# A change to a kernel

A Trainium2 kernel in raw Bass for eight cores. Each change is traced through the code before it is run; then its result is given, and at the end why.

## The inputs

From the reference program:

~~~python
D_MODEL = 1024
BATCH = 1
SEQ = 1024
DEPTH = 1
N_META = 16
D_RNN = 1280
LRU_BLOCKS = 10
LRU_BLOCK = D_RNN // LRU_BLOCKS
CONV_WIDTH = 4
LRU_C = 8.0
N_HEADS = 8
HEAD_DIM = 128
KV_RANK = 256
IDX_HEADS = 8
IDX_DIM = 64
TOPK_MAX = 256
Q_BLOCK = 128
D_FF = 4 * D_MODEL
DEEPNORM_ALPHA = (2.0 * DEPTH) ** 0.25
DEEPNORM_BETA = (8.0 * DEPTH) ** -0.25
LN_EPS = 1e-5
NEG_INF = -1e30
IN_SPLITS = (D_RNN, D_RNN, N_HEADS * HEAD_DIM, KV_RANK, IDX_HEADS * IDX_DIM, IDX_DIM, IDX_HEADS, D_MODEL, D_MODEL)
D_IN = sum(IN_SPLITS)
kernel_name = "hybrid_rglru_dsa_gated_deepnorm"
_drawn_inputs = setup_inputs
def setup_inputs(seed: int = 0) -> dict:
    key = jax.random.key(seed)
    ks = jax.random.split(key, 32)
    f32 = jnp.float32
    def nrm(k, shape, scale):
        return jax.random.normal(k, shape, f32) * scale
    u = jax.random.uniform(ks[10], (DEPTH, D_RNN), f32, 0.9, 0.999)
    a0 = u ** (1.0 / LRU_C)
    lam = jnp.log(a0) - jnp.log1p(-a0)
    return {
        "x": nrm(ks[0], (BATCH, SEQ, D_MODEL), 1.0),
        "meta_tokens": nrm(ks[1], (N_META, D_MODEL), 1.0),
        "ln_in_g": 1.0 + nrm(ks[2], (D_MODEL,), 0.02),
        "ln_in_b": nrm(ks[3], (D_MODEL,), 0.02),
        "w_in": nrm(ks[4], (DEPTH, D_MODEL, D_IN), D_MODEL ** -0.5),
        "conv_w": nrm(ks[5], (DEPTH, CONV_WIDTH, D_RNN), CONV_WIDTH ** -0.5),
        "conv_b": nrm(ks[6], (DEPTH, D_RNN), 0.02),
        "w_rg_a": nrm(ks[7], (DEPTH, LRU_BLOCKS, LRU_BLOCK, LRU_BLOCK), LRU_BLOCK ** -0.5),
        "b_rg_a": nrm(ks[8], (DEPTH, D_RNN), 0.02),
        "w_rg_x": nrm(ks[9], (DEPTH, LRU_BLOCKS, LRU_BLOCK, LRU_BLOCK), LRU_BLOCK ** -0.5),
        "b_rg_x": nrm(ks[11], (DEPTH, D_RNN), 0.02),
        "lru_lambda": lam,
        "kv_norm_g": 1.0 + nrm(ks[12], (DEPTH, KV_RANK), 0.02),
        "w_uk": nrm(ks[13], (DEPTH, N_HEADS, KV_RANK, HEAD_DIM), KV_RANK ** -0.5),
        "w_uv": nrm(ks[14], (DEPTH, N_HEADS, KV_RANK, HEAD_DIM), KV_RANK ** -0.5),
        "w_branch_a": nrm(ks[15], (DEPTH, D_RNN, D_MODEL), D_RNN ** -0.5),
        "w_branch_b": nrm(ks[16], (DEPTH, N_HEADS * HEAD_DIM, D_MODEL), (N_HEADS * HEAD_DIM) ** -0.5),
        "w_out": nrm(ks[17], (DEPTH, D_MODEL, D_MODEL), D_MODEL ** -0.5 * DEEPNORM_BETA),
        "ln1_g": 1.0 + nrm(ks[18], (DEPTH, D_MODEL), 0.02),
        "ln1_b": nrm(ks[19], (DEPTH, D_MODEL), 0.02),
        "w_up": nrm(ks[20], (DEPTH, D_MODEL, D_FF), D_MODEL ** -0.5),
        "b_up": nrm(ks[21], (DEPTH, D_FF), 0.02),
        "w_down": nrm(ks[22], (DEPTH, D_FF, D_MODEL), D_FF ** -0.5 * DEEPNORM_BETA),
        "b_down": nrm(ks[23], (DEPTH, D_MODEL), 0.02),
        "ln2_g": 1.0 + nrm(ks[24], (DEPTH, D_MODEL), 0.02),
        "ln2_b": nrm(ks[25], (DEPTH, D_MODEL), 0.02),
    }
def setup_inputs(seed=0):
    import zlib
    import numpy as np
    out = dict(_drawn_inputs(seed))
    spreads = {}
    factors = {'meta_tokens': 3.285,
     'conv_b': 2.818,
     'b_rg_a': 200.0,
     'b_rg_x': 64.0,
     'kv_norm_g': 8.0,
     'ln1_g': 2.785,
     'ln1_b': 2.688,
     'b_up': 4.592,
     'b_down': 19.037,
     'ln2_g': 23.186,
     'ln2_b': 22.849,
     'w_rg_a': 3.266}
    for name, (base, spread) in spreads.items():
        noise = np.random.default_rng([zlib.crc32(name.encode()), seed]).standard_normal(out[name].shape)
        drawn = base * np.exp(spread * noise) if base else spread * noise
        out[name] = __import__('jax').numpy.asarray(drawn.astype(out[name].dtype))
    for name, factor in factors.items():
        out[name] = (out[name] * factor).astype(out[name].dtype)
    return out
~~~

## The kernel

This version passes the check below. Parts that the changes do not touch are left out, as marked.

~~~python
from contextlib import ExitStack
import concourse.bass as bass
from concourse import mybir
F32 = mybir.dt.float32
F32R = mybir.dt.float32r
I32 = mybir.dt.int32
BF16 = mybir.dt.bfloat16
ALU = mybir.AluOpType
ACT = mybir.ActivationFunctionType
CORES = 8
P = 128
D = 1024
KC = D // P
S = 1024
META = 16
T = S + META
NT = S // P
OWN = P // CORES
D_RNN = 1280
NB = D_RNN // P
HEADS = 8
RANK = 256
RC = RANK // P
IDX_HEADS = 8
IDX_DIM = 64
N_KV = RANK + IDX_DIM + IDX_HEADS
TOPK = 256
D_FF = 4096
HALF = 512
BIAS_ROWS = (D_FF + D) // HALF
EPS = 1e-5
NEG = -1e30
ALPHA = 2.0 ** 0.25
SCALE = float(P) ** -0.5
IDX_SCALE = IDX_HEADS ** -0.5 * IDX_DIM ** -0.5
THIRD = 348
TP = 3 * THIRD
PAD = 3
PASSES = ((0, 0), (0, 1), (1, 0))
N_IN = NT + 2
ROWS = [P, META] + [P] * NT
COLS = [0, 0] + [META + P * i for i in range(NT)]
LEAD = 2
CHUNKS = NT + 1
KEYS = [META + P * (k + 1) for k in range(NT)]
UNIT = 2048
GATE_AT = KC * P
UNITS = [("qidx", i, UNIT) for i in range(2)] + [("kv", i, KC // 2 * N_KV) for i in range(2)]
UNITS += [("lru", b, (KC * P if b < NB else 0) + (2 * P if b >= 2 else 0)) for b in range(NB + 2)]
FIRST_TAIL = len(UNITS)
UNITS += [("q", i, UNIT) for i in range(4)] + [("g", i, UNIT) for i in range(2)] + [("uk", 0, UNIT)]
# ... lines 52 to 55 left out
NU = len(UNITS)
UNIT_OF = {(name, i): u for u, (name, i, _) in enumerate(UNITS)}
RING = 3
HT_SLOTS = 5
SLOTS = 2 * RING + HT_SLOTS
TAIL_SLOTS = list(range(2 * RING, SLOTS)) + [(FIRST_TAIL + n) % RING + RING * h for n in range(RING) for h in range(2)]
SLOT = [u % RING if u < FIRST_TAIL else TAIL_SLOTS[(u - FIRST_TAIL) % SLOTS] for u in range(NU)]
LRU_SPLIT = KC * P
IS_SPLIT = [not (name == "lru" and i >= NB) for name, i, _ in UNITS[:FIRST_TAIL]]
POOL_LOW = [u in (0, 2, 4) for u in range(FIRST_TAIL)]
ACC_UNITS = {"q0": ("q", 0, 2), "q1": ("q", 2, 2), "g0": ("g", 0, 2), "g1": ("g", 2, 2), "g2": ("g", 4, 1),
# ... lines 67 to 69 left out
def acc(name):
    return [("acc", name, i) for i in range(ACC_UNITS[name][2])]
def prob_rounds(k):
    chunks = list(range(1, k + 2)) + [0]
    return [chunks[c:c + 4] for c in range(0, len(chunks), 4)]
def tail_jobs():
    jobs = acc("q0") + acc("q1") + acc("g0") + [("turn", "q", m) for m in range(2)]
    jobs += [("turn", "c", m) for m in range(5)]
    jobs += [("turn", "absorb", m) for m in range(4)] + acc("g1") + [("turn", "g", 0)] + acc("g2")
    jobs += [("turn", "g", 1)] + [("turn", "g", 2)]
    fill = acc("ga0") + acc("ga1") + acc("ba") + acc("gb0") + acc("gb1")
    for s in range(NT + 2):
        jobs += [("score", s, 0)] if s < NT else []
        jobs += [fill.pop(0)] if fill else []
        if 1 <= s <= NT:
            jobs += [("turn", "prob", (s - 1, n)) for n in range(len(prob_rounds(s - 1)))]
            jobs += [fill.pop(0)] if fill else []
            jobs += [("weigh", s - 1, 0)]
        if s >= 2:
            jobs += [("turn", "o", s - 2)]
    jobs += fill + [("turn", "expand", m) for m in range(2)] + acc("bb") + [("turn", "mixed", m) for m in range(2)]
    jobs += acc("wo") + [("turn", "x1", m) for m in range(2)]
    for t in range(8):
        jobs += acc(f"up{t}") + ([("turn", "ff", t - 1)] if t else [])
    return jobs + [("turn", "ff", 7)] + acc("dn")
JOBS = tail_jobs()
ROUNDS = [j[1:] for j in JOBS if j[0] == "turn"]
ROUND_OF = [sum(j[0] == "turn" for j in JOBS[:n]) for n in range(len(JOBS))]
ACCS = []
for _j in JOBS:
    if _j[0] == "acc" and _j[1] not in ACCS:
        ACCS.append(_j[1])
ACC_BANKS = {}
for _n in ACCS:
    ACC_BANKS[_n] = (6, 7) if _n in ("ba", "bb", "wo", "dn") else (6 + int(_n[-1]) % 2,)
ACC_BY_ACT = [n for n in ACCS if n[0] in "qg"]
ACC_BY_DVE = [n for n in ACCS if n[0] not in "qg"]
def score_pieces(k):
    n = TP if k == NT - 1 else KEYS[k]
    pieces = -(-n // HALF)
    return pieces, n // pieces
def key_chunk(j):
    return (0, META) if j == 0 else (META + P * (j - 1), P)
def f32(ap):
    return ap.bitcast(F32)
def r32(ap):
    return ap.bitcast(F32R)
def refine_rsqrt(dve, var, sd, rs, tmp):
    dve.reciprocal(rs, sd)
    dve.drain()
    dve.scalar_tensor_tensor(out=tmp, in0=rs, scalar=rs, in1=var, op0=ALU.mult, op1=ALU.mult)
    dve.drain()
    dve.tensor_scalar(tmp, tmp, -0.5, 1.5, ALU.mult, ALU.add)
    dve.drain()
    dve.tensor_tensor(rs, rs, tmp, ALU.mult)
    dve.drain()
PARAMS = ("conv0", "conv1", "conv2", "conv3", "conv_b", "b_a", "b_x", "lam")
STEPS = NB + 3
EARLY_CHUNKS = 2
EARLY_JOBS = {NB: (0,), NB + 1: (1, 2), NB + 2: (3,)}
BITS = [(0, 0), (3, 0), (4, 0)] + [(2, 0)] * (NB - 3) + [(2, 3), (1, 3), (1, 0)]
def build_program(nc, io):
    es = ExitStack()
    def sb(name, shape, dt=F32):
        return es.enter_context(nc.sbuf_tensor(name, shape, dt))
    def sem(name):
        return nc.alloc_semaphore(name=name)
    ident = sb("ident", [P, P])
    unit_row = sb("unit_row", [P, NT, HEADS, OWN], BF16)
    par = sb("par", [P, len(PARAMS), NB])
    rate = sb("rate", [P, NB])
    lam_tmp = sb("lam_tmp", [P, 6, NB])
    lam_unit = sb("lam_unit", [P, NB], I32)
    core_id = sb("core_id", [1, 1], I32)
    qpos = sb("qpos", [P, 1])
    widx = sb("widx", [P, IDX_HEADS])
    eps = sb("eps", [P, 1])
    warm = sb("warm", [P, 1])
    zeros = sb("zeros", [P, KC, TP - T])
    stats = sb("stats", [P, N_IN, 2, 6])
    mv = sb("mv", [P, N_IN + 2, 2])
    var, sd, scale, tmp = (sb(n, [P, N_IN + 2]) for n in ("var", "sd", "scale", "tmp"))
    k_stats = sb("k_stats", [P, 6])
    k_mv = sb("k_mv", [P, CHUNKS, 2])
    c_ms = sb("c_ms", [P, CHUNKS])
    kv_sd = sb("kv_sd", [P, CHUNKS, 2])
    kv_rs = sb("kv_rs", [P, CHUNKS, 2])
    top, att_bias, total, inv = (sb(n, [P, NT]) for n in ("top", "att_bias", "total", "inv"))
    sel = {n: sb("sel_" + n, [P, 1], I32 if n in ("found", "bit", "cand", "neg", "more") else F32)
           for n in ("count", "rank", "rank_neg", "sign", "thr", "left", "found", "bit", "cand", "neg", "more")}
    h_own = sb("h_own", [P, D])
    maskb = sb("maskb", [P, TP], BF16)
    def region(name, columns):
        at = -(-nc.sbuf_base // 32) * 32
        sb(name, [P, columns])
        return at
    def at_columns(name, base, first, columns, dt=F32):
        return nc.alloc_sbuf_tensor_at(name, [P, columns], dt, offset=base + 4 * first)[:, :]
    B = PAD + TP + 1
    own_at = region("own_region", 2 * D)
    hTo = [at_columns(f"hTo{p}", own_at, D * p, D, F32R).rearrange("p (c n) -> p c n", c=KC) for p in range(2)]
    hTo_whole = at_columns("hTo_whole", own_at, 0, D).rearrange("p (c n) -> p c n", c=KC)
    ring_at = region("ring_region", 2 * RING * UNIT)
    select_at = region("select_region", T + T // 2)
    ctok_at = region("ctok_region", CHUNKS * RANK)
    hsel_at = region("hsel_region", NB * P)
    ht = region("ht_region", 2 * KC * TP)
    work = region("work_region", 13 * B)
    land = [at_columns(f"land{s}", ring_at, UNIT * s, UNIT) for s in range(2 * RING)]
    land += [at_columns(f"land{2 * RING + s}", ht, UNIT * s, UNIT) for s in range(HT_SLOTS)]
    slot_low = [at_columns(f"slot_low{s}", ring_at, UNIT * s, UNIT, F32R) for s in range(RING)]
    slot_high = [at_columns(f"slot_high{s}", ring_at, UNIT * (RING + s), UNIT, F32R) for s in range(RING)]
    ctok = at_columns("ctok", ctok_at, 0, CHUNKS * RANK).rearrange("p (j r) -> p j r", j=CHUNKS)
    hsel = at_columns("hsel", hsel_at, 0, NB * P).rearrange("p (b n) -> p b n", b=NB)
    hT = [t.rearrange("p (c t) -> p c t", c=KC) for t in (
        at_columns(f"hT{p}", ht, KC * TP * p, KC * TP, F32R) for p in range(2))]
# ... lines 186 to 234 left out
    ps = es.enter_context(nc.psum_tensor("ps", [P, 8, HALF], F32))
    def turned_input(n):
        return ps[:, 2 * (n % 2):2 * (n % 2) + 2, :].rearrange("p b (c n) -> p (b c) n", c=4)[:, :, 0:ROWS[n]]
    ps_qidx = ps[:, 6, :]
    ps_key = ps[:, 7, :]
    def ps_kv(j):
        return ps[0:key_chunk(j)[1], 4 + j % 2, :]
    ps_x = ps[:, 0:3, 0:THIRD]
    ps_gate = ps[:, 3:6, 0:THIRD]
    def thirds(ap):
        return ap.rearrange("p (c n) -> p c n", c=3)
    def ps_turn(m):
        return ps[:, 3 + m % 2, :]
    def ps_score(k):
        n, w = score_pieces(k)
        return ps[:, 0:n, 0:w]
# ... lines 251 to 266 left out
    cbias_ready, logits, relu_ready, summed = (sem(n) for n in ("cbias_ready", "logits", "relu_ready", "summed"))
    (x_done, x_evicted, conv_done, r_done, r_ready, i_done, i_ready, x_gated, decayed,
     folded, root_ready, driven, selected) = (sem(n) for n in (
         "x_done", "x_evicted", "conv_done", "r_done", "r_ready", "i_done", "i_ready", "x_gated", "decayed", "folded", "root_ready", "driven", "selected"))
    mask_ready, own_whole = sem("mask_ready"), sem("own_whole")
    acc_by_act, acc_by_dve, turned, t_evicted, g_folded = (sem(n) for n in (
# ... lines 273 to 278 left out
    def loads_of(u):
        return SLOT[:u + 1].count(SLOT[u])
    def uses_of(u):
        return sum(name != "lru" for name, _, _ in UNITS[:u + 1])
    def wait_slot(eng, u):
        before = [v for v in range(u) if SLOT[v] == SLOT[u] or (SLOT[u] < 2 * RING and v < FIRST_TAIL
                                                                and SLOT[v] == SLOT[u] - RING)]
        if not before and SLOT[u] >= RING:
            eng.wait_ge(x_done, NB)
        elif before and UNITS[before[-1]][0] == "lru":
            b = UNITS[before[-1]][1]
            eng.wait_ge(*((x_done, b + 1) if b < 2 else (i_done, b - 1)))
        elif before:
            eng.wait_ge(u_used, uses_of(before[-1]))
    def wait_low(eng, u):
        count = sum(IS_SPLIT[v] and POOL_LOW[v] == POOL_LOW[u] for v in range(u + 1))
        eng.wait_ge(u_low_pool if POOL_LOW[u] else u_low_dve, count)
    def raw(u):
        return land[SLOT[u]][:, 0:UNITS[u][2]]
    def split_columns(u):
        return LRU_SPLIT if UNITS[u][0] == "lru" else UNITS[u][2]
    def high(u):
        return slot_high[SLOT[u]][:, 0:split_columns(u)]
    def low(u):
        return slot_low[SLOT[u]][:, 0:split_columns(u)]
    def wait_loaded(eng, u):
        eng.wait_ge(u_loaded[SLOT[u]], 16 * loads_of(u))
    def split_high(act, u):
        wait_loaded(act, u)
        act.activation(high(u), raw(u)[:, 0:split_columns(u)], ACT.Copy).then_inc(u_high, 1)
    def split_low(eng, u):
        eng.wait_ge(u_high, sum(IS_SPLIT[:u + 1]))
        eng.tensor_tensor(low(u), raw(u)[:, 0:split_columns(u)], f32(high(u)), ALU.subtract).then_inc(
            u_low_pool if POOL_LOW[u] else u_low_dve, 1)
    def unit(name, i):
        u = UNIT_OF[name, i]
        return high(u), low(u)
    def wait_round(eng, m):
        if ROUNDS[m][0] == "g":
            eng.wait_ge(g_folded, sum(kind == "g" for kind, _ in ROUNDS[:m + 1]))
        else:
            eng.wait_ge(t_evicted, sum(kind != "g" for kind, _ in ROUNDS[:m + 1]))
    def own_columns(ap):
        return ap.rearrange("p (k j) -> p k j", j=OWN)
    def round_parts(m):
        kind, n = ROUNDS[m]
        bank = ps_turn(m)
# ... lines 326 to 337 left out
        if kind == "prob":
# ... lines 339 to 342 left out
            if full:
                js = slice(full[0], full[-1] + 1)
                out.append((four[:, 0:len(full), :], into[:, js, :]))
            if 0 in chunks:
                out.append((four[0:META, len(full), :], into[0:META, 0, :]))
            return out
        if kind == "o":
# ... lines 350 to 353 left out
    def c_chunks(n):
        return [j for j in (2 * n, 2 * n + 1) if j < CHUNKS]
    def g_blocks(n):
        return range(4 * n, min(4 * n + 4, NB))
    def last_prob(k):
        return max(m for m, (kind, n) in enumerate(ROUNDS) if kind == "prob" and n[0] == k)
    def round_of_o(k):
        return ROUNDS.index(("o", k))
    def last_round(kind):
        return max(m for m, r in enumerate(ROUNDS) if r[0] == kind)
    def acc_end(name):
        family, first, n = ACC_UNITS[name]
        return uses_of(UNIT_OF[family, first + n - 1])
    def wait_acc_read(pe, name):
        if name in ACC_BY_ACT:
            pe.wait_ge(acc_by_act, ACC_BY_ACT.index(name) + 1)
        else:
            pe.wait_ge(acc_by_dve, ACC_BY_DVE.index(name) + 1)
# ... lines 372 to 374 left out
        def load_unit(u):
            wait_slot(sp, u)
            sp.dma_start(raw(u), io["weights"][u, :, 0:UNITS[u][2]]).then_inc(u_loaded[SLOT[u]], 16)
# ... lines 378 to 413 left out
    def _(act):
        def root(n):
            rows = slice(0, ROWS[n])
            act.wait_ge(var_ready, n + 1)
            act.activation(sd[rows, n:n + 1], var[rows, n:n + 1], ACT.Sqrt).then_inc(sd_ready, 1)
        def input_high(n):
            act.wait_ge(h_turned, n + 1)
            if n == 1:
                act.wait_ge(zeroed, 1)
            dst = hTo[0][:, :, :] if n == 0 else hT[0][:, :, COLS[n]:COLS[n] + ROWS[n]]
            act.activation(dst, turned_input(n), ACT.Copy).then_inc(h_high, 1)
        def kv_squares(j):
            n = key_chunk(j)[1]
            act.wait_ge(kv_done, j + 1)
            if j >= 1:
                act.wait_ge(kv_squared, j)
            act.activation(sq_out[0:n, :], ps_kv(j)[:, 0:RANK], ACT.Square, scale=RANK ** -0.5,
                           accum_out=c_ms[0:n, j:j + 1]).then_inc(kv_squared, 1)
        def kv_roots(j):
            n = key_chunk(j)[1]
            act.wait_ge(kv_squared, j + 1)
            act.wait_ge(kv_var, j + 1)
            act.activation(kv_sd[0:n, j, 0:1], c_ms[0:n, j:j + 1], ACT.Sqrt, bias=eps[0:n, :])
            act.activation(kv_sd[0:n, j, 1:2], k_mv[0:n, j, 1:2], ACT.Sqrt, bias=eps[0:n, :]).then_inc(kv_sd_ready, 1)
        def key_high(j):
            at, n = key_chunk(j)
            act.wait_ge(k_turned, j + 3)
            act.activation(kT2[0][:, at:at + n], ps_key[:, 0:n], ACT.Copy).then_inc(k_high, 1)
        def query_high():
            act.wait_ge(u_used, uses_of(UNIT_OF["qidx", 1]))
            act.activation(r32(q_tok[:, :, 0:IDX_DIM]), ps_qidx.rearrange("p (h n) -> p h n", h=IDX_HEADS),
                           ACT.Copy).then_inc(qidx_high, 1)
        def query_stack(m):
            act.wait_ge(k_turned, m + 1)
            act.activation(qs[:, 4 * m:4 * m + 4, :], ps_key.rearrange("p (h n) -> p h n", n=P),
                           ACT.Copy).then_inc(qs_ready, 1)
# ... lines 450 to 475 left out
        for h in range(IDX_HEADS):
# ... lines 477 to 482 left out
            act.activation(relu[h % 2][:, 2 * THIRD:T], ps[:, 5, 0:T - 2 * THIRD], ACT.Relu).then_inc(relu_ready, 1)
        def tail_job(n):
            kind, name, i = JOBS[n]
            m = ROUND_OF[n]
            if kind == "acc" and i == ACC_UNITS[name][2] - 1 and name in ACC_BY_ACT:
                act.wait_ge(u_used, acc_end(name))
                t, src, by = int(name[-1]), ps[:, ACC_BANKS[name][0], :], 1.0
                if name[0] == "q":
                    dst, func = q_own[:, HALF * t:HALF * t + HALF], ACT.Copy
                elif name[:2] == "ga":
                    dst, func, by = tanh_a[:, HALF * t:HALF * t + HALF], ACT.Tanh, 0.5
                elif name[:2] == "gb":
                    dst, func, by = tanh_b[:, HALF * t:HALF * t + HALF], ACT.Tanh, 0.5
                else:
                    w = min(HALF, D_RNN - HALF * t)
                    dst, func, src = g_own[:, 0:w], ACT.Gelu_apprx_tanh, src[:, 0:w]
                    if t >= 1:
                        act.wait_ge(turned, ROUNDS.index(("g", t - 1)) + 1)
                act.activation(dst, src, func, scale=by).then_inc(acc_by_act, 1)
            elif kind == "turn":
                if name != "g":
                    act.wait_ge(turned, m + 1)
                    if name == "c" and i == 0:
                        act.wait_ge(selected, NB)
                    if name == "prob" and i[0] >= 2 and i[1] == 0:
                        act.wait_ge(weighed, i[0] - 1)
                    func = ACT.Square if name == "ff" else ACT.Copy
                    for src, dst in round_parts(m):
                        last = act.activation(dst, src, func, scale=0.5 if name == "mixed" else 1.0)
                    last.then_inc(t_evicted, 1)
                if name == "mixed" and i == 1:
                    act.wait_ge(mixed_ready, 2)
                    act.dma_start(mlp_bias[0:BIAS_ROWS, :], io["mlp_bias"]).then_inc(late_loaded["mlp_bias"], 16)
                    for const, dst in (("ln1_g", ln1_g), ("ln1_b", ln1_b)):
                        act.dma_start(dst, io[const].partition_broadcast(P)).then_inc(late_loaded[const], 16)
            elif kind == "score":
                k = name
                pieces, w = score_pieces(k)
                act.wait_ge(biased, k + 1)
                if k >= 2:
                    act.wait_ge(turned, last_prob(k - 2) + 1)
                act.activation(prob[k % 2][:, 0:pieces * w].rearrange("p (c n) -> p c n", c=pieces), ps_score(k),
                               ACT.Exp, bias=att_bias[:, k:k + 1], scale=SCALE,
                               accum_out=total[:, k:k + 1]).then_inc(exped, 1)
            elif kind == "weigh":
                k = name
                act.wait_ge(weighed, k + 1)
                act.wait_ge(inv_ready, k + 1)
                if k >= 1:
                    act.wait_ge(turned, round_of_o(k - 1) + 1)
                act.activation(o_row, ps_weigh, ACT.Copy, scale=inv[:, k:k + 1]).then_inc(o_ready, 1)
            if kind == "acc" and i == ACC_UNITS[name][2] - 1 and name in ("wo", "dn"):
                v = 1 if name == "wo" else 2
                act.activation(warm[:, :], eps[:, :], ACT.Sqrt)
                act.wait_ge(var1, v)
                act.activation(sd[:, N_IN + v - 1:N_IN + v], var[:, N_IN + v - 1:N_IN + v], ACT.Sqrt).then_inc(sd1, 1)
        def column(name, b):
            return par[:, PARAMS.index(name), b:b + 1]
        for b in range(STEPS):
            gr, gi = b - 2, b - 3
            if 1 <= b <= NB:
                act.wait_ge(x_done, b)
                if b >= 2:
                    act.wait_ge(conv_done, b - 1)
                else:
                    act.wait_ge(summed, IDX_HEADS)
                    act.wait_ge(par_loaded, 16)
                act.activation(thirds(x_pad[:, PAD:PAD + TP]), ps_x, ACT.Copy)
                if b >= 4:
                    act.wait_ge(x_gated, b - 3)
                act.activation(thirds(conv[(b - 1) % 3]), ps_x, ACT.Identity, bias=column("conv_b", b - 1),
                               scale=column("conv3", b - 1)).then_inc(x_evicted, 1)
            if gi >= 0:
                act.wait_ge(i_done, gi + 1)
                if gi >= 1:
                    act.wait_ge(driven, gi)
                act.activation(thirds(i_gate), ps_gate, ACT.Tanh, bias=column("b_x", gi), scale=0.5).then_inc(i_ready, 1)
                act.wait_ge(folded, gi + 1)
                act.activation(th, th, ACT.Sqrt, scale=-0.25).then_inc(root_ready, 1)
            if b == STEPS - 1:
                tail_job(0)
                tail_job(1)
            if b + 2 < NB:
                split_high(act, UNIT_OF["lru", b + 2])
            if 0 <= gr < NB:
                act.wait_ge(r_done, gr + 1)
                if gr == 0:
                    act.wait_ge(rate_ready, 1)
                act.drain()
                act.activation(thirds(r_gate), ps_gate, ACT.Tanh, bias=column("b_a", gr), scale=0.5).then_inc(r_ready, 1)
                act.drain()
                if gr >= 1:
                    act.wait_ge(selected, gr)
                half = rate[:, gr:gr + 1]
                act.activation(a_dec, r_gate, ACT.Exp, scale=half, bias=half)
                act.activation(th, r_gate, ACT.Tanh, scale=half, bias=half)
                act.drain()
                act.activation(hid, a_dec, ACT.Square).then_inc(decayed, 1)
            if b == 1:
                act.wait_ge(lam_neg, 1)
                act.activation(lam_tmp[:, 1, :], lam_tmp[:, 0, :], ACT.Exp).then_inc(lam_exp, 1)
                act.wait_ge(lam_plus, 1)
                act.activation(lam_tmp[:, 3, :], lam_tmp[:, 2, :], ACT.Ln).then_inc(lam_log, 1)
        for n in range(2, len(JOBS)):
            tail_job(n)
        for e in range(2):
            half = slice(HALF * e, HALF * e + HALF)
            act.wait_ge(x1_ready, 3 + e)
            act.dma_start(io["out"][:, half], x1[:, half]).then_inc(stored, 16)
    @block.vector
    def _(dve):
        dve.memset(eps[:, :], EPS).then_inc(eps_ready, 1)
        dve.memset(zeros[:, :, :], 0.0)
        dve.drain()
        for p in range(2):
            last = dve.tensor_copy(hT[p][:, :, T:TP], zeros[:, :, :])
        last.then_inc(zeroed, 1)
        dve.memset(ctok[:, 0, :], 0.0)
        dve.memset(maskb[:, T:TP], NEG)
        def statistics(n):
            rows = slice(0, ROWS[n])
            dve.wait_ge(x_loaded[n], 16)
            for c in range(2):
                dve.bn_stats(stats[rows, n, c, :], xin[n][rows, HALF * c:HALF * c + HALF])
            dve.drain()
            dve.bn_aggr(mv[rows, n, :], stats[rows, n, :, :])
            dve.drain()
            dve.tensor_tensor(var[rows, n:n + 1], mv[rows, n, 1:2], eps[rows, :], ALU.add).then_inc(var_ready, 1)
        def normalise(n):
            rows, c = slice(0, ROWS[n]), slice(n, n + 1)
            if n == 0:
                dve.wait_ge(gain_loaded, 16)
                dve.wait_ge(shift_loaded, 16)
            dve.scalar_tensor_tensor(out=xin[n][rows, :], in0=xin[n][rows, :], scalar=mv[rows, n, 0:1],
                                     in1=gain[rows, :], op0=ALU.subtract, op1=ALU.mult)
            dve.wait_ge(sd_ready, n + 1)
            refine_rsqrt(dve, var[rows, c], sd[rows, c], scale[rows, c], tmp[rows, c])
            out = h_own[:, :] if n == 0 else xin[n][rows, :]
            dve.scalar_tensor_tensor(out=out, in0=xin[n][rows, :], scalar=scale[rows, c], in1=shift_in[rows, :],
                                     op0=ALU.mult, op1=ALU.add).then_inc(h_ready, 1)
        def input_low(n):
            dve.wait_ge(h_high, n + 1)
            cols = slice(COLS[n], COLS[n] + ROWS[n])
            hi, lo = (hTo[p][:, :, :] if n == 0 else hT[p][:, :, cols] for p in range(2))
            dve.tensor_tensor(lo, turned_input(n), f32(hi), ALU.subtract).then_inc(h_low, 1)
        def query_low():
            dve.wait_ge(qidx_high, 1)
            dve.tensor_tensor(r32(q_tok[:, :, IDX_DIM:P]), ps_qidx.rearrange("p (h n) -> p h n", h=IDX_HEADS),
                              q_tok[:, :, 0:IDX_DIM], ALU.subtract).then_inc(qidx_low, 1)
        def key_statistics(j):
            n = key_chunk(j)[1]
            dve.wait_ge(kv_squared, j + 1)
            dve.bn_stats(k_stats[0:n, :], ps_kv(j)[:, RANK:RANK + IDX_DIM])
            dve.drain()
            dve.bn_aggr(k_mv[0:n, j, :], k_stats[0:n, :]).then_inc(kv_var, 1)
        def key_norm(j):
            n = key_chunk(j)[1]
            dve.wait_ge(kv_sd_ready, j + 1)
# ... lines 641 to 653 left out
        def key_low(j):
            at, n = key_chunk(j)
            dve.wait_ge(k_high, j + 1)
            dve.tensor_tensor(kT2[1][:, at:at + n], ps_key[:, 0:n], f32(kT2[0][:, at:at + n]),
                              ALU.subtract).then_inc(k_low, 1)
# ... lines 659 to 696 left out
        def select_setup():
            dve.tensor_scalar(junk, scores, 0.0, 0.0, ALU.is_ge, ALU.add, accum_out=sel["count"][:, :])
            dve.memset(sel["rank_neg"][:, :], float(T - TOPK + 1))
            dve.memset(sel["rank"][:, :], float(TOPK))
            dve.memset(sel["found"][:, :], 0)
            dve.memset(sel["bit"][:, :], 1 << 30)
            dve.drain()
            dve.tensor_scalar(sel["neg"][:, :], sel["count"][:, :], float(TOPK), None, ALU.is_lt)
            dve.tensor_scalar(sel["sign"][:, :], sel["count"][:, :], float(TOPK), None, ALU.is_ge)
            dve.drain()
            dve.copy_predicated(sel["rank"][:, :], sel["neg"][:, :], sel["rank_neg"][:, :])
            dve.tensor_scalar(sel["sign"][:, :], sel["sign"][:, :], 2.0, -1.0, ALU.mult, ALU.add)
            dve.drain()
            dve.tensor_scalar(scores, scores, sel["sign"][:, 0:1], None, ALU.mult)
            dve.drain()
        def select_bit():
            dve.tensor_tensor(sel["cand"][:, :], sel["found"][:, :], sel["bit"][:, :], ALU.bitwise_or)
            dve.drain()
            dve.tensor_scalar(junk, scores, f32(sel["cand"][:, 0:1]), 0.0, ALU.is_ge, ALU.add,
                              accum_out=sel["count"][:, :])
            dve.tensor_scalar(sel["bit"][:, :], sel["bit"][:, :], 1, None, ALU.logical_shift_right)
            dve.drain()
            dve.tensor_tensor(sel["more"][:, :], sel["count"][:, :], sel["rank"][:, :], ALU.is_ge)
            dve.drain()
            dve.copy_predicated(sel["found"][:, :], sel["more"][:, :], sel["cand"][:, :])
            dve.drain()
# ... lines 723 to 732 left out
        def mask_ties():
            dve.tensor_tensor_scan(order, equal, equal, 0.0, ALU.add, ALU.max)
            dve.drain()
            dve.scalar_tensor_tensor(out=equal, in0=order, scalar=sel["left"][:, 0:1], in1=equal, op0=ALU.is_le,
                                     op1=ALU.mult)
            dve.drain()
        def mask_write():
            dve.tensor_tensor(order, above, equal, ALU.add)
            dve.drain()
            dve.tensor_scalar(order, order, -1.0, -NEG, ALU.add, ALU.mult)
            dve.drain()
            dve.tensor_tensor(maskb[:, 0:T], order, maskb[:, 0:T], ALU.min).then_inc(mask_ready, 1)
        def column(name, b):
            return par[:, PARAMS.index(name), b:b + 1]
        dve.wait_ge(core_loaded, 16)
        core = dve.value_load(core_id[0:1, 0:1], min_val=0, max_val=CORES - 1)
# ... lines 749 to 756 left out
        def recur(g):
            dve.wait_ge(i_ready, g + 1)
            dve.scalar_tensor_tensor(out=i_gate, in0=i_gate, scalar=1.0, in1=conv[g % 3], op0=ALU.add,
                                     op1=ALU.mult).then_inc(x_gated, 1)
            dve.drain()
            dve.wait_ge(root_ready, g + 1)
            dve.tensor_tensor(th, th, i_gate, ALU.mult).then_inc(driven, 1)
            dve.drain()
            dve.tensor_tensor_scan(hid, a_dec, th, 0.0, ALU.mult, ALU.add)
            dve.drain()
            state = hid[:, META:T].rearrange("p (k c j) -> p k c j", k=NT, c=CORES)
            dve.tensor_copy(own_columns(hsel[:, g, :]), state[:, :, bass.ds(core, 1), :].rearrange(
                "p k c j -> p k (c j)")).then_inc(selected, 1)
# ... lines 770 to 787 left out
        def two_banks(ap):
            return ap.rearrange("p (b n) -> p b n", b=2)
        def tail_job(n):
            kind, name, i = JOBS[n]
            m = ROUND_OF[n]
            if kind == "acc" and i == ACC_UNITS[name][2] - 1 and name in ACC_BY_DVE:
                dve.wait_ge(u_used, acc_end(name))
                banks = ps[:, ACC_BANKS[name][0]:ACC_BANKS[name][-1] + 1, :]
                if name == "ba":
                    dve.wait_ge(acc_by_act, ACC_BY_ACT.index("ga1") + 1)
                    dve.scalar_tensor_tensor(out=two_banks(y_a), in0=two_banks(tanh_a), scalar=1.0, in1=banks, op0=ALU.add,
                                             op1=ALU.mult).then_inc(acc_by_dve, 1)
                elif name == "bb":
                    dve.wait_ge(acc_by_act, ACC_BY_ACT.index("gb1") + 1)
                    for e in range(2):
                        half = slice(HALF * e, HALF * e + HALF)
                        last = dve.scalar_tensor_tensor(out=mixed[:, half], in0=tanh_b[:, half], scalar=1.0,
                                                        in1=banks[:, e, :], op0=ALU.add, op1=ALU.mult)
                        if e == 1:
                            last.then_inc(acc_by_dve, 1)
                        dve.drain()
                        dve.tensor_tensor(mixed[:, half], mixed[:, half], y_a[:, half], ALU.add).then_inc(mixed_ready, 1)
                elif name == "wo":
                    dve.scalar_tensor_tensor(out=two_banks(res), in0=two_banks(h_own[:, :]), scalar=ALPHA, in1=banks,
                                             op0=ALU.mult, op1=ALU.add).then_inc(acc_by_dve, 1)
                    dve.drain()
                    finish_norm(0, res, ("ln1_g", ln1_g), ("ln1_b", ln1_b), x1)
                elif name == "dn":
                    dve.scalar_tensor_tensor(out=two_banks(res), in0=two_banks(x1), scalar=ALPHA, in1=banks,
                                             op0=ALU.mult, op1=ALU.add).then_inc(acc_by_dve, 1)
                    dve.drain()
                    finish_norm(1, res, ("ln2_g", ln2_g), ("ln2_b", ln2_b), x1)
                else:
                    t = int(name[2:])
                    if t >= 2:
                        dve.wait_ge(turned, ROUNDS.index(("ff", t - 2)) + 1)
                    dve.tensor_scalar(ff[t % 2], banks[:, 0, :], 0.0, None, ALU.max).then_inc(acc_by_dve, 1)
            elif kind == "turn":
                if name == "g":
                    dve.wait_ge(turned, m + 1)
                    bl = g_blocks(i)
                    own = hsel[:, bl[0]:bl[-1] + 1, :]
                    src = ps_turn(m).rearrange("p (c n) -> p c n", n=P)[:, 0:len(bl), :]
                    dve.tensor_tensor(own, src, own, ALU.mult).then_inc(g_folded, 1)
                elif name == "c" and i == 0:
                    dve.tensor_copy(cT[:, :, T:TP], zeros[:, 0:RC, :]).then_inc(zeroed, 1)
            elif kind == "score":
                k = name
                dve.wait_ge(scored, k + 1)
                dve.tensor_reduce(top[:, k:k + 1], ps_score(k), mybir.AxisListType.XY, ALU.max)
                dve.drain()
                dve.tensor_scalar(att_bias[:, k:k + 1], top[:, k:k + 1], -SCALE, None, ALU.mult).then_inc(biased, 1)
            elif kind == "weigh":
                k = name
                dve.wait_ge(exped, k + 1)
                dve.reciprocal(inv[:, k:k + 1], total[:, k:k + 1]).then_inc(inv_ready, 1)
        def decay_rate():
            dve.wait_ge(par_loaded, 16)
            lam = par[:, PARAMS.index("lam"), :]
            dve.tensor_scalar(lam_tmp[:, 5, :], lam, -1.0, None, ALU.mult)
            dve.drain()
            dve.tensor_tensor(lam_tmp[:, 0, :], lam_tmp[:, 5, :], lam, ALU.min).then_inc(lam_neg, 1)
            dve.wait_ge(lam_exp, 1)
            dve.tensor_scalar(lam_tmp[:, 2, :], lam_tmp[:, 1, :], 1.0, None, ALU.add).then_inc(lam_plus, 1)
            dve.wait_ge(lam_log, 1)
            dve.tensor_scalar(lam_tmp[:, 4, :], lam_tmp[:, 2, :], -1.0, 1e-30, ALU.add, ALU.max)
            dve.tensor_scalar(lam_unit[:, :], lam_tmp[:, 2, :], 1.0, None, ALU.is_equal)
            dve.drain()
            dve.reciprocal(lam_tmp[:, 2, :], lam_tmp[:, 4, :])
            dve.drain()
            dve.tensor_tensor(lam_tmp[:, 2, :], lam_tmp[:, 2, :], lam_tmp[:, 1, :], ALU.mult)
            dve.drain()
            dve.tensor_tensor(lam_tmp[:, 3, :], lam_tmp[:, 3, :], lam_tmp[:, 2, :], ALU.mult)
            dve.drain()
            dve.copy_predicated(lam_tmp[:, 3, :], lam_unit[:, :], lam_tmp[:, 1, :])
            dve.drain()
            dve.scalar_tensor_tensor(out=lam_tmp[:, 3, :], in0=lam_tmp[:, 5, :], scalar=0.0, in1=lam_tmp[:, 3, :],
                                     op0=ALU.max, op1=ALU.add)
            dve.drain()
            dve.tensor_scalar(rate[:, :], lam_tmp[:, 3, :], -4.0, None, ALU.mult)
            first, last = PARAMS.index("b_a"), PARAMS.index("b_x")
            dve.tensor_scalar(par[:, first:last + 1, :], par[:, first:last + 1, :], 0.5, None, ALU.mult).then_inc(rate_ready, 1)
        for b in range(STEPS):
            gr, gi = b - 2, b - 3
            if 1 <= b <= NB:
                convolve(b - 1)
            if 0 <= gi < NB - 1:
                recur(gi)
            if b + 1 < NB:
                split_low(dve, UNIT_OF["lru", b + 1])
            if b == 1:
                decay_rate()
                select_setup()
            for _ in range(BITS[b][0]):
                select_bit()
            if gi == NB - 1:
                recur(gi)
            if 0 <= gr < NB:
                dve.wait_ge(decayed, gr + 1)
                dve.scalar_tensor_tensor(out=th, in0=hid, scalar=1.0, in1=th, op0=ALU.add,
                                         op1=ALU.mult).then_inc(folded, 1)
            for _ in range(BITS[b][1]):
                select_bit()
        for n in range(len(JOBS)):
            tail_job(n)
            if JOBS[n] == ("turn", "c", 0):
                mask_above()
            if JOBS[n] == ("turn", "c", 2):
                mask_ties()
            if JOBS[n] == ("turn", "c", 4):
                mask_write()
    @block.tensor
    def _(pe):
        def product(out, stationary, moving, start, stop):
            for n_pass, (a, b) in enumerate(PASSES):
                last = pe.matmul(out, stationary[a], moving[b], start=start and n_pass == 0, stop=stop and n_pass == 2)
            return last
        def turn_input(n):
            rows = ROWS[n]
            src = h_own[:, :] if n == 0 else xin[n][0:rows, :]
            pe.wait_ge(h_ready, n + 1)
            if n >= 2:
                pe.wait_ge(h_low, n - 1)
            for c in range(KC):
                last = pe.transpose(turned_input(n)[:, c, :], src[:, P * c:P * c + P], ident[0:rows, 0:rows])
            last.then_inc(h_turned, 1)
        def index_queries():
            pe.wait_ge(h_low, 1)
            w = IDX_HEADS * IDX_DIM // 2
            for i in range(2):
                wait_low(pe, UNIT_OF["qidx", i])
                for c in range(KC):
                    last = product(ps_qidx[:, w * i:w * i + w], [hTo[p][:, c, :] for p in range(2)],
                                   [x[:, w * c:w * c + w] for x in unit("qidx", i)], c == 0, c == KC - 1)
                last.then_inc(u_used, 1)
        def kv_unit(c, cols):
            hi, lo = unit("kv", c // (KC // 2))
            at = N_KV * (c % (KC // 2))
            return [x[:, at + cols.start:at + cols.stop] for x in (hi, lo)]
        def keys(j):
            at, n = key_chunk(j)
            pe.wait_ge(h_low, j + 2)
            if j == 0:
                wait_low(pe, UNIT_OF["kv", 0])
                wait_low(pe, UNIT_OF["kv", 1])
            if j >= 2:
                pe.wait_ge(k_ready, j - 1)
            for c in range(KC):
                last = product(ps_kv(j)[:, 0:RANK + IDX_DIM], [hT[p][:, c, at:at + n] for p in range(2)],
                               kv_unit(c, slice(0, RANK + IDX_DIM)), c == 0, c == KC - 1)
            last.then_inc(kv_done, 1)
        def index_weights():
            pe.wait_ge(qidx_low, 1)
            for c in range(KC):
                last = product(ps[:, 6, 0:IDX_HEADS], [hTo[p][:, c, :] for p in range(2)],
                               kv_unit(c, slice(RANK + IDX_DIM, N_KV)), c == 0, c == KC - 1)
            last.then_inc(widx_done, 1)
        def turn_queries(m):
            pe.wait_ge(qidx_low, 1)
            if m:
                pe.wait_ge(qs_ready, m)
            for e in range(4):
                last = pe.transpose(ps_key[:, P * e:P * e + P], q_tok[:, 4 * m + e, :], ident[:, :])
            last.then_inc(k_turned, 1)
        def turn_keys(j):
            n = key_chunk(j)[1]
            pe.wait_ge(k_ready, j + 1)
            if j == 0:
                pe.wait_ge(qs_ready, 2)
            else:
                pe.wait_ge(k_low, j)
            pe.transpose(ps_key[:, 0:n], k_tok[0:n, :], ident[0:n, 0:n]).then_inc(k_turned, 1)
        pe.wait_ge(id_ready, 1)
        def recurrent_input(b, c):
            w = [x[:, P * c:P * c + P] for x in unit("lru", b)]
            for n_pass, (wa, xb) in enumerate(PASSES):
                for q in range(3):
                    last = pe.matmul(ps[:, q, 0:THIRD], w[wa], hT[xb][:, c, THIRD * q:THIRD * q + THIRD],
                                     start=c == 0 and n_pass == 0, stop=c == KC - 1 and n_pass == 2)
            return last
# ... lines 968 to 999 left out
        def gate(g, which):
            at = (GATE_AT if g + 2 < NB else 0) + P * which
            w = raw(UNIT_OF["lru", g + 2])[:, at:at + P]
            for q in range(3):
                last = pe.matmul(ps[:, 3 + q, 0:THIRD], w, conv[g % 3][:, THIRD * q:THIRD * q + THIRD],
                                 start=True, stop=True)
            return last
        def input_half(b, half):
            for c in range(KC // 2 * half, KC // 2 * half + KC // 2):
                if b > 0 or c >= EARLY_CHUNKS:
                    last = recurrent_input(b, c)
                if b == 0:
                    logits_of(c)
            return last
        def add_bias(bank, row):
            pe.matmul(ps[:, bank, :], ident[0:BIAS_ROWS, row:row + 1].broadcast_to([BIAS_ROWS, P]),
                      mlp_bias[0:BIAS_ROWS, :], start=True, stop=False)
        def wide(name, i):
            family, first, parts = ACC_UNITS[name]
            x = x1T if family == "up" else hTo_whole
            if name == "q0" and i == 0:
                pe.wait_ge(own_whole, 1)
            n, w = (KC // 2, HALF) if parts == 2 else (KC, HALF // 2)
            if family == "up" and i == 0:
                add_bias(ACC_BANKS[name][0], first // 2)
            weights = raw(UNIT_OF[family, first + i])
            for c in range(n):
                k = n * i + c
                last = pe.matmul(ps[:, ACC_BANKS[name][0], 0:w], x[:, k, :], weights[:, w * c:w * c + w],
                                 start=k == 0 and family != "up", stop=k == KC - 1)
            return last
        def long(name, i):
            family, first, parts = ACC_UNITS[name]
            x = {"ba": hsel, "bb": oT, "wo": mixT, "dn": ffT}[name]
            if name == "dn" and i == 0:
                for q in range(2):
                    add_bias(6 + q, D_FF // HALF + q)
            weights = raw(UNIT_OF[family, first + i])
            for c in range(2):
                k = 2 * i + c
                for q in range(2):
                    at = D * c + HALF * q
                    last = pe.matmul(ps[:, 6 + q, :], x[:, k, :], weights[:, at:at + HALF],
                                     start=k == 0 and name != "dn", stop=k == 2 * parts - 1)
            return last
        def accumulate(name, i):
            family, first, parts = ACC_UNITS[name]
            u = UNIT_OF[family, first + i]
            if i == 0:
                for before in ACCS[max(0, ACCS.index(name) - 2):ACCS.index(name)]:
                    if set(ACC_BANKS[before]) & set(ACC_BANKS[name]):
                        wait_acc_read(pe, before)
                if name == "up0":
                    pe.wait_ge(late_loaded["mlp_bias"], 16)
                if name in ("ba", "bb", "wo") or family == "up":
                    wait_round(pe, last_round({"ba": "g", "bb": "expand", "wo": "mixed", "up": "x1"}[family]))
            if name == "dn" and i % 2 == 0:
                wait_round(pe, ROUNDS.index(("ff", i // 2)))
            wait_loaded(pe, u)
            last = wide(name, i) if len(ACC_BANKS[name]) == 1 else long(name, i)
            last.then_inc(u_used, 2 if UNITS[u - 1][0] in ("uk", "uv") else 1)
        def turn(m, kind, n):
            if m >= 2:
                wait_round(pe, m - 2)
            bank = ps_turn(m)
            def flip(slot, src, rows=P, cols=P):
                return pe.transpose(bank[0:cols, P * slot:P * slot + rows], src, ident[0:rows, 0:rows])
            if kind in ("q", "g"):
                pe.wait_ge(acc_by_act, ACC_BY_ACT.index(f"{kind}{n}") + 1)
                for e in range(4 if kind == "q" else len(g_blocks(n))):
                    at = P * (4 * n + e) if kind == "q" else P * e
                    last = flip(e, (q_own if kind == "q" else g_own)[:, at:at + P])
            elif kind == "c":
                for e, j in enumerate(c_chunks(n)):
                    rows = key_chunk(j)[1]
                    for r in range(RC):
                        last = flip(RC * e + r, ctok[0:rows, j, P * r:P * r + P], rows)
            elif kind == "absorb":
                if n == 0:
                    wait_round(pe, last_round("q"))
                    wait_loaded(pe, UNIT_OF["uk", 0])
                for e in range(2):
                    h = 2 * n + e
                    for r in range(RC):
                        at = RANK * h + P * r
                        out = RANK * e + P * r
                        last = pe.matmul(bank[:, out:out + P], raw(UNIT_OF["uk", 0])[:, at:at + P], qT[:, h, :],
                                         start=True, stop=True)
            elif kind == "prob":
                k, part_of = n
                if part_of == 0:
                    pe.wait_ge(exped, k + 1)
                for e, j in enumerate(prob_rounds(k)[part_of]):
                    at, w = key_chunk(j)
                    last = flip(e, prob[k % 2][:, at:at + w], P, w)
            elif kind == "o":
                pe.wait_ge(o_ready, n + 1)
                for r in range(RC):
                    last = flip(r, o_row[:, P * r:P * r + P])
            elif kind == "expand":
                if n == 0:
                    wait_round(pe, last_round("o"))
                    wait_loaded(pe, UNIT_OF["uv", 0])
                for e in range(4):
                    h = 4 * n + e
                    for r in range(RC):
                        at = (HEADS * r + h) * P
                        last = pe.matmul(bank[:, P * e:P * e + P], raw(UNIT_OF["uv", 0])[:, at:at + P],
                                         lat[:, r, :, h, :], start=r == 0, stop=r == RC - 1)
            else:
                src = {"mixed": mixed, "x1": x1, "ff": ff[n % 2]}[kind]
                if kind == "ff":
                    pe.wait_ge(acc_by_dve, ACC_BY_DVE.index(f"up{n}") + 1)
                else:
                    pe.wait_ge(mixed_ready if kind == "mixed" else x1_ready, n + 1)
                for e in range(4):
                    at = P * e if kind == "ff" else P * (4 * n + e)
                    last = flip(e, src[:, at:at + P])
            last.then_inc(turned, 1)
# ... lines 1119 to 1136 left out
        def weigh(k):
# ... lines 1138 to 1143 left out
            last.then_inc(weighed, 1)
        def tail_job(n):
            kind, name, i = JOBS[n]
            if kind == "acc":
                accumulate(name, i)
            elif kind == "turn":
                turn(ROUND_OF[n], name, i)
            elif kind == "score":
                score(name)
            elif kind == "weigh":
                weigh(name)
        for b in range(STEPS):
            gr, gi = b - 2, b - 3
            if gi >= 0:
                pe.wait_ge(r_ready, gi + 1)
                gate(gi, 1).then_inc(i_done, 1)
            if b < NB:
                wait_low(pe, UNIT_OF["lru", b])
                if b >= 1:
                    pe.wait_ge(x_evicted, b)
                input_half(b, 0)
            elif b < NB + 2:
                wait_loaded(pe, UNIT_OF["lru", b])
            if 0 <= gr < NB:
                pe.wait_ge(conv_done, gr + 1)
                if gr >= 1:
                    pe.wait_ge(i_ready, gr)
                else:
                    pe.wait_ge(relu_ready, IDX_HEADS)
                gate(gr, 0).then_inc(r_done, 1)
            if b < NB:
                input_half(b, 1).then_inc(x_done, 1)
            for n in EARLY_JOBS.get(b, ()):
                tail_job(n)
        for n in range(EARLY_JOBS[STEPS - 1][-1] + 1, len(JOBS)):
            tail_job(n)
    es.close()
def layout(inputs):
    import numpy as np
    v = {n: np.asarray(a) for n, a in inputs.items()}
    widths = (D_RNN, D_RNN, HEADS * P, RANK, IDX_HEADS * IDX_DIM, IDX_DIM, IDX_HEADS, D, D)
    start = [sum(widths[:n]) for n in range(len(widths) + 1)]
    w_in = v["w_in"][0]
    x_lru, g_lru, w_q, w_c, w_qi, w_ki, w_wi, w_ga, w_gb = (w_in[:, a:b] for a, b in zip(start, start[1:]))
    gates = np.concatenate([v["w_rg_a"][0], v["w_rg_x"][0]], axis=2)
    w_kv = np.concatenate([w_c, w_ki, w_wi], axis=1)
    def rows(w):
        return w.reshape(-1, P, w.shape[1]).transpose(1, 0, 2).reshape(P, -1)
    def tile_half(w, i):
        w = w[:, HALF * (i // 2):HALF * (i // 2) + HALF]
        return rows(w) if w.shape[1] < HALF else rows(w[D // 2 * (i % 2):D // 2 * (i % 2) + D // 2])
    def row_pair(w, i):
        return rows(w[2 * P * i:2 * P * i + 2 * P])
    def recurrence(b):
        parts = [rows(x_lru[:, P * b:P * b + P])] if b < NB else []
        return np.concatenate(parts + ([gates[b - 2]] if b >= 2 else []), axis=1)
    half = IDX_HEADS * IDX_DIM // 2
# ... lines 1201 to 1216 left out
    return {
        "x": v["x"][0], "meta": v["meta_tokens"], "weights": weights,
        "ln_in_g": v["ln_in_g"], "ln_in_b": v["ln_in_b"], "kv_norm_g": v["kv_norm_g"][0],
        "lru_params": np.ascontiguousarray(np.stack(params).reshape(len(params), NB, P).transpose(2, 0, 1)),
        "mlp_bias": np.concatenate([v["b_up"][0], v["b_down"][0]]).reshape(-1, HALF),
        "ln1_g": v["ln1_g"][0], "ln1_b": v["ln1_b"][0],
# ... lines 1223 to 1225 left out
def kernel(**inputs):
# ... lines 1227 to 1233 left out
    for core in range(CORES):
# ... lines 1235 to 1238 left out
    io = {n: nc.dram_tensor(f"in_{n}", a.shape, mybir.dt.from_np(a.dtype), kind="ExternalInput").ap()
          for n, a in maps[0].items()}
    io["out"] = nc.dram_tensor("out_0", (P, D), F32, kind="ExternalOutput").ap()
# ... lines 1242 to 1246 left out
~~~

## The check

Each version is built for the chip and then run in the instruction-level simulator with its race detector on. The run must end, and the outputs must be finite and agree with the reference within bounds. A version can fail by a data race, a semaphore race, a deadlock, NaN or inf, wrong values, a read of memory that it has not written, or a refusal by the build. The simulator fills memory that was never written with NaN and refuses most reads of bytes that still belong to an earlier tile.

## Change 1, to the kernel above

~~~diff
--- before.py
+++ after.py
@@ -126,8 +126,9 @@
 PARAMS = ("conv0", "conv1", "conv2", "conv3", "conv_b", "b_a", "b_x", "lam")
 STEPS = NB + 3
 EARLY_CHUNKS = 2
-EARLY_JOBS = {NB: (0,), NB + 1: (1, 2), NB + 2: (3,)}
-BITS = [(0, 0), (3, 0), (4, 0)] + [(2, 0)] * (NB - 3) + [(2, 3), (1, 3), (1, 0)]
+EARLY_JOBS = {NB: (0, 1), NB + 1: (2, 3), NB + 2: (4, 5)}
+EARLY_EVICTS = {NB + 1: (0, 1), NB + 2: (2, 3)}
+BITS = [0, 3, 4] + [3] * (NB - 2) + [0, 0]
 def build_program(nc, io):
     es = ExitStack()
     def sb(name, shape, dt=F32):
@@ -559,9 +560,6 @@
                 act.activation(thirds(i_gate), ps_gate, ACT.Tanh, bias=column("b_x", gi), scale=0.5).then_inc(i_ready, 1)
                 act.wait_ge(folded, gi + 1)
                 act.activation(th, th, ACT.Sqrt, scale=-0.25).then_inc(root_ready, 1)
-            if b == STEPS - 1:
-                tail_job(0)
-                tail_job(1)
             if b + 2 < NB:
                 split_high(act, UNIT_OF["lru", b + 2])
             if 0 <= gr < NB:
@@ -578,12 +576,14 @@
                 act.activation(th, r_gate, ACT.Tanh, scale=half, bias=half)
                 act.drain()
                 act.activation(hid, a_dec, ACT.Square).then_inc(decayed, 1)
+            for n in EARLY_EVICTS.get(b, ()):
+                tail_job(n)
             if b == 1:
                 act.wait_ge(lam_neg, 1)
                 act.activation(lam_tmp[:, 1, :], lam_tmp[:, 0, :], ACT.Exp).then_inc(lam_exp, 1)
                 act.wait_ge(lam_plus, 1)
                 act.activation(lam_tmp[:, 3, :], lam_tmp[:, 2, :], ACT.Ln).then_inc(lam_log, 1)
-        for n in range(2, len(JOBS)):
+        for n in range(4, len(JOBS)):
             tail_job(n)
         for e in range(2):
             half = slice(HALF * e, HALF * e + HALF)
@@ -878,7 +878,7 @@
             if b == 1:
                 decay_rate()
                 select_setup()
-            for _ in range(BITS[b][0]):
+            for _ in range(BITS[b]):
                 select_bit()
             if gi == NB - 1:
                 recur(gi)
@@ -886,8 +886,6 @@
                 dve.wait_ge(decayed, gr + 1)
                 dve.scalar_tensor_tensor(out=th, in0=hid, scalar=1.0, in1=th, op0=ALU.add,
                                          op1=ALU.mult).then_inc(folded, 1)
-            for _ in range(BITS[b][1]):
-                select_bit()
         for n in range(len(JOBS)):
             tail_job(n)
             if JOBS[n] == ("turn", "c", 0):
~~~

### Trace

1. The hunks, in order.
- Constants: `EARLY_JOBS` goes from {10:(0,), 11:(1,2), 12:(3,)} to {10:(0,1), 11:(2,3), 12:(4,5)}. `EARLY_EVICTS` {11:(0,1), 12:(2,3)} is new. `BITS` becomes a flat list. Touched: PSUM banks 6 and 7, `u_used`, `u_loaded`, `acc_by_act`.
- ACT loop: `tail_job(0)` and `tail_job(1)` leave the middle of b=12.
- ACT loop: `tail_job(n)` for `EARLY_EVICTS` is placed after the `decayed` block. The final loop starts at 4.
- DVE: one `BITS[b]` loop runs before the last recur.
- DVE: the second select loop, after `folded`, is gone. Touched: `sel`, `junk`, `scores`.

2. Is the number of select bits kept? Old: 3 + 4 + 7·2 + 5 + 4 + 1 = 31. New: 0 + 3 + 4 + 8·3 + 0 + 0 = 31, over 3 + 8 + 2 = 13 entries, which is STEPS. `sel["bit"]` starts at 1 << 30, so 31 trips test bits 30 to 0. That closes.

3. Does removing the bits after `folded` drop a wait or a drain that the recurrence needs? At b=11 DVE runs `recur(8)`, no bits, then `wait_ge(decayed, 10)` and the fold of `th`. ACT raises `decayed` to 10 only after `wait_ge(selected, 9)`, so the scan and the copy of `recur(8)` are over before `hid` and `th` are rewritten. At b=12 `recur(9)` reads `th` after `root_ready` 10, which ACT raises after `folded` 10. `i_gate` is read after `i_ready` 10. Each `select_bit` ends in a drain, and the last bits now fall at b=10, well before the tail's mask work. Closed.

4. Job numbering: `JOBS` begins with q0 (jobs 0, 1), q1 (2, 3), g0 (4, 5), then `("turn","q",0)` at 6 and `("turn","q",1)` at 7. PE runs 0 to 5 in the loop, then starts at `EARLY_JOBS[12][-1] + 1` = 6. ACT runs 0 to 3 early, then from 4. No job is missed or repeated.

5. Can the early waits deadlock? ACT at the end of b=11 waits `u_used` for q0, which PE raises in jobs 0 and 1 at b=10. PE job 4 (g0, bank 6) looks back over q0 and q1; q0 shares bank 6, so it waits `acc_by_act` >= 1, raised by ACT at the end of b=11. ACT gets there through `r_done` 10, issued by PE at b=11, and `selected` 9 from DVE. PE at b=12 needs `r_ready` 10, which is earlier still. ACT at b=12 needs `i_done` 10, issued before job 4. No cycle.

6. Are the weights of jobs 4 and 5 obtainable? FIRST_TAIL = 16. Units 16 to 20 take slots 6 to 10, and `wait_slot` asks for `x_done` 10, complete at b=9. Unit 21 takes slot 1; its last predecessor is unit 13, `lru` 9, so it waits `i_done` >= 8, which `gate(7,1)` gives at b=10. Units loaded in order need nothing later. Part of the SP program is left out, so its exact order cannot be seen.

7. Does the earlier write of `q_own` by q0 hit live work data? Its address is in omitted lines. Only q0's eviction moves; q1's stays after the b=12 root. At the end of b=11 ACT has passed `r_done` 10, which follows PE's `conv_done` 10, and `selected` 9. The buffers still live (`a_dec`, `th`, `hid`, `conv[0]`) were live at the old place too, and `r_gate` has only earlier reads on ACT itself, which the `act.drain()` before the Square into `hid` covers. Nothing printed becomes newly exposed.

8. Who else used `acc_by_act` >= 1 as an ordering? The turn code has, for kinds q and g, `pe.wait_ge(acc_by_act, ACC_BY_ACT.index(f"{kind}{n}") + 1)`. For `("turn","q",0)` this is `acc_by_act` >= 1, and m = 0 skips `if m >= 2: wait_round(...)`. The output is `ps_turn(0)` = `ps[:, 3 + 0 % 2, :]`, that is bank 3, columns 0 to 511.

9. What else lives in bank 3? `ps_gate = ps[:, 3:6, 0:THIRD]` covers banks 3, 4 and 5. At b=12 PE runs `gate(9, 1).then_inc(i_done, 1)` and ACT then reads `thirds(i_gate), ps_gate` by Tanh, raising `i_ready` to 10. Does PE wait for that read before overwriting bank 3?
- Old order on ACT at b=12: Tanh from `ps_gate`, Sqrt on `th`, then `tail_job(1)` raising `acc_by_act` to 1. Turn 0's wait for 1 therefore also covered the gate read.
- New order on ACT: at the end of b=11, `tail_job(1)` raises `acc_by_act` to 1. Only then, at b=12, come `wait_ge(i_done, 10)`, `wait_ge(driven, 9)` and the read of `ps_gate`.

10. Is there another path from that read to PE? After `gate(9,1)` PE meets: job 4, `acc_by_act` >= 1 and `u_loaded` for unit 20; job 5, `u_loaded` for unit 21, whose slot wait is `i_done` 8; turn 0, `acc_by_act` >= 1. PE's last `i_ready` wait is `pe.wait_ge(i_ready, gr)` with gr = 9 at b=11, so the value 10 is never waited for. `acc_by_act` 2, which does follow the read, is waited for only by turn 1 (`q1`). Nothing orders turn 0's transposes into bank 3 after ACT's read of `ps_gate`.

11. Could the g0 products between them hide it? They take PE time, but completion of those matmuls says nothing of ACT. ACT's read may be held by `driven` 9. The Trainium skill's PSUM page says that a TensorE write and a ScalarE read on the same bank and quadrant at once raise a collision; here the bytes overlap as well, in columns 0 to 347. If the transposes land first, the gate of block 9 is also lost.

12. Remaining places. Turn 1 writes bank 4 after `acc_by_act` 2, raised after the b=12 read, so it is ordered. Job 2 on bank 7 and ACT's read of bank 6 are different banks. The g0 eviction stays after the loop on ACT. Neither adds a fault.

13. Weighing: the counts, slots and waits show no cycle, and the select arithmetic is kept. The one fault is lost ordering: moving the q0 eviction before the last `ps_gate` read leaves turn 0's write to bank 3 unordered with that read. The missing edge exists on every schedule, whether or not the accesses meet in time, so the race detector is expected to report it before any value is compared.

Verdict before the run: it fails with a data race (chance of passing: 6 in 100).

### Result

The version failed with a data race.

~~~text
PsumBankConflict: PSUM bank conflict (core 0): Activation READ(ps) and the earlier PE WRITE(ps) both use PSUM bank 3, partitions 0-31, and nothing orders them: the earlier instruction is PE instruction #1240 and engine Activation is only synchronized with PE instructions through #1229.
Prior Instruction I-3324 :  PE Matmult out=[dt.float32@ps_set+1792:[[4096, 128], [1, 128]]] in=[dt.float32@ident_set:[[128, 128], [1, 128]], dt.float32@q_own_110_set+256:[[1024, 128], [1, 128]]] start_tensor_calc=True stop_tensor_calc=True is_transpose=True tile_size=(128, 128) tile_position=(0, 0) 
Current Instruction I-707 : ACT Activation wait:S[driven]>=9 out=[dt.float32@i_gate_102_set:[[1044, 128], [1, 1044]]] in=[dt.float32@ps_set+1536:[[4096, 128], [512, 3], [1, 348]], dt.float32@par_set+69:[[80, 128], [1, 1]], 0.5, 0] func=ActivationFunctionType.Tanh  update:S[i_ready]++1
~~~

## Trying a fix

Steps 8 to 10 found this: PE #1240 is turn 0's transpose at `ps` column 1792, bank 3; I-707 is the last `i_gate` Tanh. PE must wait for `i_ready` 10 before turn 0, which keeps the early eviction; turn 1's `acc_by_act` 2 already follows that read.

~~~diff
--- before.py
+++ after.py
@@ -1058,4 +1058,6 @@
             last.then_inc(u_used, 2 if UNITS[u - 1][0] in ("uk", "uv") else 1)
         def turn(m, kind, n):
+            if m == 0:
+                pe.wait_ge(i_ready, NB)
             if m >= 2:
                 wait_round(pe, m - 2)
~~~

The tenth `i_ready` increment belongs to the very Tanh that reads `ps_gate`, so turn 0 starts only after it. That Tanh needs `i_done` 10, issued by PE before job 4, and `driven` 9, which DVE raises from earlier gates, so no cycle arises. The count is exactly NB. The remaining risk is a second race at the earlier write of `q_own`, whose placement is left out; step 7 shows nothing printed newly exposed, so that risk is small. Chance of passing: 91 in 100.

The patched version passed the check.

The run confirms that waiting for `i_ready` 10 before turn 0 closes the reported conflict, with no deadlock and no second race; the patched version was not run on a chip. The patch cures the fault, since the increment it waits for is made by the instruction that reads the gate. It gives up only the overlap of turn 0's transposes with that read; the early jobs and evictions all stay.

## Why change 1 failed

PE may reuse a PSUM bank and quadrant only after an increment ordered behind the last read of that bank and quadrant. A wait that an increment made before that read already satisfies does not order the reuse after the read. Before the change, the q0 eviction stood behind the gate read in ACT's program, so its increment covered both. A chip could be harmed: by the Trainium skill's PSUM page, a colliding read mostly gets wrong data. Transposes landing first destroy the gate values.

The trace in hindsight. The verdict was right, and steps 8 to 10 decided it. Two side remarks are false, and neither changes the verdict. Step 10 says that `acc_by_act` 2 is waited for only by turn 1; the first job of g1 waits for it too, through `wait_acc_read` for q1, since both use bank 7, but that job comes after turn 0. Step 11 says that ACT's read may be held by `driven` 9; ACT has already passed `selected` 9 at b = 11, and `recur(8)` raises `driven` to 9 before `selected` to 9, so that wait is already met. The read is still held by `i_done` 10.

The counts hold when redone: 31 bits before and after, jobs 0 to 5 early, unit 21 in slot 1. Step 6 noted that part of the SP program is left out; step 7 rested on the unprinted address of `q_own`. The patched version passes with q0's eviction still early, which settles both doubts for the simulator, and the deadlock question of step 5.

To carry over. When an eviction and its semaphore increment move earlier on an engine, list every wait on that count and check which other reads and writes, here the last `ps_gate` read before bank 3 is reused, were ordered only because they preceded the increment.
